# A change to a kernel

A Trainium2 kernel in raw Bass. Each change is traced through the code before it is run; then its result is given, and at the end why.

## The inputs

From the reference program:

~~~python
D_MODEL = 1024
BATCH = 1
SEQ = 256
DEPTH = 2
DEC_BATCH = 8
DEC_SEQ = 8
PAST_LEN = 2048
PAGE_SIZE = 128
D_MIX = D_MODEL
D_A = D_MIX // 2
N_A = 64
H_A = D_A // N_A
D_B = D_MIX - D_A
H_B = 4
DK_B = D_B // H_B
R_W = 64
R_A = 64
R_G = 128
RWKV_COLS = 3 * D_A + R_W + R_A + R_G
MLSTM_COLS = 4 * D_B + 2 * H_B
IN_COLS = RWKV_COLS + MLSTM_COLS
RWKV_SPLITS = [D_A, 2 * D_A, 3 * D_A, 3 * D_A + R_W, 3 * D_A + R_W + R_A]
MLSTM_SPLITS = [2 * D_B, 3 * D_B, 4 * D_B, 4 * D_B + H_B]
CONV_W = 4
CHUNK = 64
D_FF = 2816
ALPHA = (2.0 * DEPTH) ** 0.25
BETA = (8.0 * DEPTH) ** -0.25
LN_EPS = 1e-5
GN_EPS = 64e-5
MH_EPS = 1e-6
kernel_name = 'hymba_rwkv7_mlstm_macaron_deepnorm_step'
~~~

The reference program's inputs, by name, type and shape:

~~~text
x_prompt: float32 [1, 256, 1024]
x_sample: float32 [8, 8, 1024]
state_shift: float32 [2, 8, 1792]
state_wkv: float32 [2, 8, 8, 64, 64]
state_conv: float32 [2, 8, 3, 1024]
state_C: float32 [2, 8, 4, 128, 128]
state_n: float32 [2, 8, 4, 128]
state_m: float32 [2, 8, 4]
ffn1_wg: float32 [2, 1024, 2816]
ffn1_wu: float32 [2, 1024, 2816]
ffn1_wd: float32 [2, 2816, 1024]
ln1_g: float32 [2, 1024]
ln1_b: float32 [2, 1024]
w_in: float32 [2, 1024, 3848]
mu_shift: float32 [2, 1792]
w0: float32 [2, 512]
w2: float32 [2, 64, 512]
a0: float32 [2, 512]
a2: float32 [2, 64, 512]
g2: float32 [2, 128, 512]
k_k: float32 [2, 512]
k_a: float32 [2, 512]
r_k: float32 [2, 8, 64]
gn_g: float32 [2, 512]
gn_b: float32 [2, 512]
conv_w: float32 [2, 4, 1024]
conv_b: float32 [2, 1024]
i_bias: float32 [2, 4]
f_bias: float32 [2, 4]
mh_g: float32 [2, 512]
w_out: float32 [2, 1024, 1024]
ln2_g: float32 [2, 1024]
ln2_b: float32 [2, 1024]
ffn2_wg: float32 [2, 1024, 2816]
ffn2_wu: float32 [2, 1024, 2816]
ffn2_wd: float32 [2, 2816, 1024]
ln3_g: float32 [2, 1024]
ln3_b: float32 [2, 1024]
~~~

## The kernel

This version passes the check below. Parts that the changes do not touch are left out, as marked.

~~~python
import math
from contextlib import ExitStack
import concourse.bass as bass
from concourse import mybir
ALU = mybir.AluOpType
ACT = mybir.ActivationFunctionType
F32 = mybir.dt.float32
F32R = mybir.dt.float32r
AX_X = mybir.AxisListType.X
P = 128
NEG = -1e30
E_HALF = math.exp(-0.5)
class Signal:
    def __init__(self, sem, n, head=0):
        self.sem, self.n, self.head = sem, n, head
    def by(self, L, k):
        return L * self.n + (self.head + k)
def hymba_kernel(nc, I, O):
    DEPTH, DM, FF = I["ffn1_wg"].shape
# ... lines 20 to 22 left out
    T = TP + TS
    HA, NA = I["state_wkv"].shape[2:4]
    HB, DK = I["state_C"].shape[2:4]
    CW = I["conv_w"].shape[1]
    DA, DB = HA * NA, HB * DK
# ... lines 28 to 32 left out
    KT = DM // P
    NFF = FF // P
    CH = 64
    NPC = TP // CH
    NCH = NPC + 1
    NJ = DA // P
    NRW = 3 * NJ + 2
    NQK = 2 * DB // P
    NIN = NQK + 2 * HB + NRW
    RCOLS = I["mu_shift"].shape[1]
    GCOL = RCOLS + 4 * DB
    LEAD = CW - 1
    SEG = LEAD + ST
    S0C = LEAD + TP
    W = S0C + SB * SEG
# ... lines 48 to 50 left out
    RS = 4
    NUP, NDN = 2 * NFF, NFF // 2
    FFN = NUP + 2 * NDN
    U1 = 0
    WI = U1 + FFN
    WO = WI + NIN
    U2 = WO + KT
    NPOS = U2 + FFN
    LOOK = 3
# ... lines 60 to 66 left out
    with ExitStack() as ctx:
        def sb(name, shape, dt=F32):
            return ctx.enter_context(nc.sbuf_tensor(name, shape, dt))
        def signal(name, n, head=0):
            return Signal(ctx.enter_context(nc.semaphore(name)), n, head)
        raw = sb("raw", [P, RS, KT * P])
        with ExitStack() as rings:
# ... lines 74 to 80 stand in the diff
        spare = sb("spare", [P, 2 * KT * T])
        z = sb("z", [P, KT, T])
        ident = sb("ident", [P, P])
        ones = sb("ones", [P, P])
        means = sb("means", [P, P])
        headones = sb("headones", [P, P])
# ... lines 87 to 101 left out
        V_CW = V_CB + NQK
        NV1 = V_CW + CW * NQK
        V_LN = NV1
        NV2 = 6 * KT
        vec = sb("vec", [P, NV1 + NV2])
# ... lines 107 to 113 stand in the diff
            n = math.prod(dims)
            assert at + n <= of.shape[1], (at, dims)
            v = of[0:rows, at:at + n]
            if len(dims) == 1:
                return v
            names = " ".join(f"d{i}" for i in range(len(dims)))
            return v.rearrange(f"p ({names}) -> p {names}", **{f"d{i}": d for i, d in enumerate(dims)})
        FB = 16000 + RCOLS + 2 * DB
        silu = area(FB, 2, T)
# ... lines 123 to 128 stand in the diff
        hist_shift = area(16000, P, rows=SB * NRW)
        hist_conv = area(16000 + P, 2, P, rows=HALF)
        xrows = area(OPEN, NTT, DM)
# ... lines 132 to 178 left out
        slot = lambda c: (c + 1) % NCH
# ... lines 180 to 209 left out
        PART = [slice(q * CH, (q + 1) * CH) for q in range(2)]
        bank = [ctx.enter_context(nc.psum_tensor(f"bank{i}", [P, 512], F32)) for i in range(8)]
        raw_in = [signal(f"raw_in{s}", 0) for s in range(RS)]
        hi_ready = signal("hi_ready", NPOS)
        lo_ready = signal("lo_ready", NPOS)
        used = signal("used", NPOS)
# ... lines 216 to 222 left out
        x_ready = signal("x_ready", 3 * KT)
        silu_ready = signal("silu_ready", 2 * NFF)
        up_done = signal("up_done", 2 * NFF, 2)
        hl_done = signal("hl_done", 2 * NFF, 2)
        z_ready = signal("z_ready", 3 * KT)
        sq_ready = signal("sq_ready", 3 * KT)
        group_ready = signal("group_ready", 3)
        stats_ready = signal("stats_ready", 3)
        msq_ready = signal("msq_ready", 3)
# ... lines 232 to 237 stand in the diff
        vec_turned = signal("vec_turned", 1)
        vec_ready = signal("vec_ready", 1)
        hist_in = signal("hist_in", 48)
# ... lines 241 to 254 left out
        m_out = signal("m_out", 32)
# ... lines 256 to 296 left out
        n_out = signal("n_out", 48)
# ... lines 298 to 328 left out
        wkv_left = signal("wkv_left", 32)
# ... lines 330 to 357 left out
        def bcast(ap, dim, n):
            sh = list(ap.shape)
            sh[dim] = n
            return ap.broadcast_to(sh)
# ... lines 362 to 369 left out
        def heads4(b, at=0):
# ... lines 371 to 1524 left out
        def memory_term(pool, L, j):
            own = bcast(bmask[:, :].rearrange("p (b o) -> p b o", o=1), 2, NA)
            for q in range(2):
                src = bcast(bkt[NPC][:, j, q:q + 1, :], 1, SB)
                last = pool.tensor_tensor(bktm[j][q], src, own, ALU.mult)
            last.then_inc(memory_terms.sem, 1)
        def pool_mixers(pool, L):
# ... lines 1532 to 1595 left out
            dma(lay(O["p_n"]).rearrange("l b h d -> (l b h) d"), nrow[0:HB, :]).then_inc(n_out.sem, 16)
            dma(lay(O["s_n"]).rearrange("l b h d -> (l b h) d"), nrow[HB:HB + SB * HB, :]).then_inc(n_out.sem, 16)
            pool.wait_ge(sw_ready.sem, sw_ready.by(L, NJ + 1))
            carry(pool)
            dma(lay(O["p_wkv"]).rearrange("l b (j q) v k -> (q v) (l b j) k", q=2), pwkv_out[:, :, :]).then_inc(
                wkv_left.sem, 16)
            dma(lay(O["s_wkv"]).rearrange("l b (j q) v k -> (q v) (l b j) k", q=2),
                wkv_out[:, :, :, :].rearrange("p b j k -> p (b j) k")).then_inc(wkv_left.sem, 16)
        def slot_of(L, p):
            return (L * NPOS + p) % RS
        def each(eng, first, count, body):
            turns = count // RS
            if turns > 1:
                with eng.Fori(0, turns) as i:
                    for u in range(RS):
                        body(first + u, i)
            else:
                for u in range(RS * turns):
                    body(first + u, 0)
            for u in range(RS * turns, count):
                body(first + u, 0)
# ... lines 1617 to 1622 stand in the diff
                   I["x_sample"].rearrange("b t d -> (b t) d")]
            for n, (_, rows) in enumerate(TT):
                sp.dma_start(xrows[0:rows, n, :], tok[n]).then_inc(rows_in[n].sem, 16)
            for L in range(DEPTH):
                def load(p, i, src):
                    slot = slot_of(L, p)
                    dst = raw[:, slot, :].rearrange("p (k n) -> p k n", n=src.shape[-1])
                    if L or p >= RS:
                        sp.wait_ge(lo_ready.sem, lo_ready.by(L, RS * i + p - RS + 1))
                    sp.dma_start(dst, src).then_inc(raw_in[slot].sem, 16)
                def columns(w, col, n=P):
                    return w[bass.ds(L, 1), :, bass.ds(col, n)].rearrange("l (k p) n -> p (l k) n", p=P)
                def ffn(base, wg, wu, wd):
                    def up(p, i):
                        d = p - base
                        src = columns(wg if d % 2 == 0 else wu, (i * (RS // 2) + d // 2) * P)
                        load(p, i, src)
# ... lines 1640 to 1642 left out
                    for half in range(2):
                        first = base + NUP + half * NDN
                        def down(p, i):
                            src = wd[bass.ds(L, 1), bass.ds((i * RS + (p - first)) * 2 * P, 2 * P),
# ... lines 1647 to 1681 left out
        def three_passes(pe, out, slot, at, hi, lo, start, stop):
            w_hi, w_lo = whi[:, slot, at:at + P], wlo[:, slot, at:at + P]
            pe.matmul(out, w_hi, hi, start=start, stop=False)
            pe.matmul(out, w_hi, lo, start=False, stop=False)
            return pe.matmul(out, w_lo, hi, start=False, stop=stop)
        @block.tensor
        def _(pe):
            pe.wait_ge(ident_ready.sem, 1)
            for n, (at, rows) in enumerate(TT):
                pe.wait_ge(rows_in[n].sem, 16)
                for k in range(KT):
                    mm = pe.transpose(bank[k][:, at:at + rows], xrows[0:rows, n, k * P:(k + 1) * P],
# ... lines 1694 to 1696 left out
            for L in range(DEPTH):
# ... lines 1698 to 1702 left out
                def early_chunk(p, out):
# ... lines 1704 to 1708 left out
                    last.then_inc(used.sem, 1)
                def first_chunks(base, which, outs):
                    for n in range(LOOK):
                        pe.wait_ge(lo_ready.sem, lo_ready.by(L, base + n + 1))
                    before = KT * (which - 1)
                    for k in range(KT + 1):
                        if k < KT:
                            pe.wait_ge(xh_ready.sem, xh_ready.by(L, before + k + 1))
                            for n in range(LOOK):
                                slot = slot_of(L, base + n)
                                for w in (whi, wlo):
                                    pe.matmul(outs[n], w[:, slot, k * P:(k + 1) * P], xh[:, k, :],
                                              start=(k == 0 and w is whi), stop=False)
                        if k:
                            pe.wait_ge(x_ready.sem, x_ready.by(L, before + k))
                            for n in range(LOOK):
                                last = pe.matmul(outs[n], whi[:, slot_of(L, base + n), (k - 1) * P:k * P],
# ... lines 1726 to 1731 stand in the diff
                    order = [*range(NJ, KT), *range(NJ)]
                    for n in range(LOOK):
                        pe.wait_ge(lo_ready.sem, lo_ready.by(L, WO + n + 1))
                    for k in order:
                        if k < NJ:
                            pe.wait_ge(ya_split.sem, ya_split.by(L, k + 1))
                        for n in range(LOOK):
                            last = three_passes(pe, bank[WO_BANKS[n]][:, 0:T], slot_of(L, WO + n), k * P, xh[:, k, :],
                                                xl[:, k, :], k == order[0], k == order[-1])
                            if k == order[-1]:
                                last.then_inc(used.sem, 1)
                def ln_sums_of_group(which):
                    pe.wait_ge(group_ready.sem, group_ready.by(L, which + 1))
                    for out, src in zip(LN_SUMS[which], (zsum, sqsum)):
                        pe.matmul(out[:, 0:T], means[:, :], src, start=True, stop=False)
                def ln_sums(which):
                    sums = LN_SUMS[which]
                    for o in range(GROUP[which], KT):
                        pe.wait_ge(z_ready.sem, z_ready.by(L, which * KT + o + 1))
                        pe.matmul(sums[0][:, 0:T], means[:, :], z[:, o, :], start=False, stop=(o == KT - 1))
                        pe.wait_ge(sq_ready.sem, sq_ready.by(L, which * KT + o + 1))
                        mm = pe.matmul(sums[1][:, 0:T], means[:, :], sq[:, o, :], start=False, stop=(o == KT - 1))
                    mm.then_inc(stats_ready.sem, 1)
                def ffn(base, f, which):
                    def up(p, i):
                        d = p - base
# ... lines 1758 to 1783 stand in the diff
                                pe.wait_ge(hl_done.sem, hl_done.by(L, f * NFF + 2 * RS * i + 2 * (p - first) + 2))
                            for k2 in range(2):
                                k = 2 * RS * i + 2 * (p - first) + k2
                                for o in range(4):
                                    hid = lambda t: (t[:, k, :] if isinstance(i, int) else
                                                     t[:, bass.ds(k, 1), :].rearrange("p k t -> p (k t)"))
                                    last = three_passes(
                                        pe, banks[o], slot_of(L, p), (4 * k2 + o) * P, hid(hh), hid(hl),
                                        p == first and k2 == 0, p == first + NDN - 1 and k2 == 1)
                            last.then_inc(used.sem, 1)
                        down(first, 0)
# ... lines 1795 to 1804 stand in the diff
                for i in range(2):
                    last = turn(pe, bank[7][:, i * HALF:(i + 1) * HALF], hist_conv[:, i, :])
                last.then_inc(hist_turned.sem, 1)
# ... lines 1808 to 1834 left out
                for p in range(WO + LOOK, WO + KT):
                    if p == WO + 3:
                        pe.wait_ge(sw_ready.sem, sw_ready.by(L, NJ + 1))
# ... lines 1838 to 1845 stand in the diff
                for half in range(2):
                    for k in range(4):
                        last = pe.transpose(bank[2 * n + half][0:rows, k * P:(k + 1) * P],
                                            x[:, 4 * half + k, at:at + rows], ident[:, :])
                    last.then_inc(end_turned.sem, 1)
        @block.scalar
        def _(act):
            act.wait_ge(ident_ready.sem, 1)
            act.activation(early, ident[0:1, 0:1], ACT.Copy)
            for L in range(DEPTH):
                def split_hi(p, i=0):
                    slot = slot_of(L, p)
                    act.wait_ge(raw_in[slot].sem, 16 * (i + (L * NPOS + p) // RS + 1))
                    if L or p >= RS:
                        act.wait_ge(used.sem, used.by(L, RS * i + p - RS + 1))
                    act.activation(whi[:, slot, :], raw[:, slot, :], ACT.Copy).then_inc(hi_ready.sem, 1)
                def squares(first, last, which):
# ... lines 1863 to 1876 stand in the diff
                        act.wait_ge(norm_ready.sem, norm_ready.by(L, which * KT + o + 1))
                        if not last_norm:
                            act.activation(xh[:, o, :], z[:, o, :], ACT.Identity,
                                           bias=vec[:, g0 + KT + o:g0 + KT + o + 1]).then_inc(xh_ready.sem, 1)
                    for o in range(KT):
                        act.activation(x[:, o, :], z[:, o, :], ACT.Identity,
                                       bias=vec[:, g0 + KT + o:g0 + KT + o + 1]).then_inc(xf_ready.sem, 1)
                def ffn(base, f, which, follow):
                    def up(p, i):
                        split_hi(p + LOOK, i)
                        d = p - base
                        if d % 2:
                            pair = (RS // 2) * i + d // 2
                            act.wait_ge(used.sem, used.by(L, RS * i + p))
# ... lines 1891 to 1909 stand in the diff
                        act.activation(xh[:, k, :], x[:, k, :], ACT.Copy).then_inc(x0_hi.sem, 1)
                        if k in (3, 6):
                            split_hi(k // 3 - 1)
                    split_hi(2)
# ... lines 1914 to 1943 left out
                        second_exponents(act, L)
                    if t == 24:
                        copy_gate_columns(act, L)
# ... lines 1947 to 1958 stand in the diff
                act.activation(xrows[0:rows, n, 4 * P:8 * P], bank[2 * n + 1][0:rows, :], ACT.Copy).then_inc(
                    end_high.sem, 1)
        @block.vector
        def _(dve):
            dve.nop().then_inc(up_done.sem, 2)
            dve.nop().then_inc(hl_done.sem, 2)
# ... lines 1965 to 1967 left out
            for L in range(DEPTH):
                def split_lo(p, i=0):
                    slot = slot_of(L, p)
                    dve.wait_ge(hi_ready.sem, hi_ready.by(L, RS * i + p + 1))
                    dve.tensor_tensor(wlo[:, slot, :], raw[:, slot, :], whi[:, slot, :].bitcast(F32),
                                      ALU.subtract).then_inc(lo_ready.sem, 1)
                def residual(first, last, which, c, b0, done):
                    dve.wait_ge(xf_ready.sem, xf_ready.by(L, which * KT))
                    for o in range(first, last):
                        dve.wait_ge(used.sem, used.by(L, done(o)))
# ... lines 1978 to 1991 stand in the diff
                        dve.tensor_tensor(z[:, o:o + 2, :], z[:, o:o + 2, :],
                                          bcast(mean.rearrange("p (k t) -> p k t", k=1), 1, 2), ALU.subtract)
                    dve.drain()
                    dve.wait_ge(rstd_ready.sem, rstd_ready.by(L, which + 1))
                    g0 = V_LN + which * 2 * KT
                    last_norm = L == DEPTH - 1 and which == 2
                    def low(o):
                        dve.wait_ge(xh_ready.sem, xh_ready.by(L, which * KT + o + 1))
                        dve.scalar_tensor_tensor(out=xl[:, o, :], in0=z[:, o, :],
                                                 scalar=vec[:, g0 + KT + o:g0 + KT + o + 1],
                                                 in1=xh[:, o, :].bitcast(F32), op0=ALU.add,
                                                 op1=ALU.subtract).then_inc(x_ready.sem, 1)
                    for o in range(KT):
                        dve.scalar_tensor_tensor(out=z[:, o, :], in0=z[:, o, :], scalar=vec[:, g0 + o:g0 + o + 1],
                                                 in1=rstd, op0=ALU.mult, op1=ALU.mult).then_inc(norm_ready.sem, 1)
                        if o + 6 < KT:
                            dve.tensor_tensor(z[:, o + 6, :], z[:, o + 6, :], mean, ALU.subtract)
                        dve.drain()
                        if o and not last_norm:
                            low(o - 1)
                    if not last_norm:
                        low(KT - 1)
                def ffn(base, f, which, follow):
                    def up(p, i):
                        split_lo(p + LOOK, i)
                        d = p - base
                        if d % 2:
                            s = (d // 2) % 2
                            pair = f * NFF + (RS // 2) * i + d // 2
# ... lines 2021 to 2047 stand in the diff
                ffn(U1, 0, 0, range(WI, WI + LOOK))
                presets(dve, L)
                for t in range(NIN):
                    if t + LOOK < NIN:
                        split_lo(WI + t + LOOK)
# ... lines 2053 to 2083 left out
                vector_mixers(dve, L, split_lo)
                def mixed(p):
                    residual(p, p + 1, 1, 1.0 / ALPHA, WO_BANKS[p % 4], lambda o: WO + o + 1)
                split_lo(WO + LOOK)
                for p in range(LOOK):
# ... lines 2089 to 2098 stand in the diff
                dve.tensor_copy(xrows[0:rows, n, 0:4 * P], bank[2 * n][0:rows, :]).then_inc(end_low.sem, 1)
        @block.gpsimd
        def _(pool):
            make_identity(pool)
            for k in range(KT):
                pool.wait_ge(x0_hi.sem, k + 1)
                pool.tensor_tensor(xl[:, k, :], x[:, k, :], xh[:, k, :].bitcast(F32), ALU.subtract).then_inc(
                    x0_low.sem, 1)
            for L in range(DEPTH):
                start_layer(pool, L)
# ... lines 2109 to 2115 stand in the diff
                    with pool.Fori(0, NFF // 2) as i:
                        one(0, i)
                        one(1, i)
                def group_sums(which):
                    for o in range(1, GROUP[which]):
# ... lines 2121 to 2125 left out
                    last.then_inc(group_ready.sem, 1)
# ... lines 2127 to 2131 left out
                pool.wait_ge(xf_ready.sem, xf_ready.by(L, KT))
# ... lines 2133 to 2144 left out
def kernel(**inputs):
# ... lines 2146 to 2154 left out
    for name, like in _OUTS:
# ... lines 2156 to 2158 left out
        outs[name] = nc.dram_tensor(f"out_{name}", shape, F32, kind="ExternalOutput").ap()
# ... lines 2160 to 2162 left out
~~~

## The check

Each version is built for the chip and then run in the instruction-level simulator with its race detector on. The run must end, and the outputs must be finite and agree with the reference within bounds. A version can fail by a data race, a semaphore race, a deadlock, NaN or inf, wrong values, a read of memory that it has not written, or a refusal by the build. The simulator fills memory that was never written with NaN and refuses most reads of bytes that still belong to an earlier tile.

## Change 1, to the kernel above

~~~diff
--- before.py
+++ after.py
@@ -74,7 +74,10 @@
             whi = rings.enter_context(nc.sbuf_tensor("whi", [P, RS, KT * P], F32R))
             wlo = rings.enter_context(nc.sbuf_tensor("wlo", [P, RS, KT * P], F32R))
         ring = sb("ring", [P, 2 * RS * KT * P])
-        x = sb("x", [P, KT, T])
+        with ExitStack() as unscaled:
+            rhi = unscaled.enter_context(nc.sbuf_tensor("rhi", [P, KT, T + 2], F32R))
+        xwide = sb("x", [P, KT, T + 2])
+        x = xwide[:, :, 0:T]
         with ExitStack() as split:
             xh = split.enter_context(nc.sbuf_tensor("xh", [P, KT, T], F32R))
             xl = split.enter_context(nc.sbuf_tensor("xl", [P, KT, T], F32R))
@@ -107,7 +110,9 @@
         with ExitStack() as hidden:
             hh = hidden.enter_context(nc.sbuf_tensor("hh", [P, NFF, T], F32R))
             hl = hidden.enter_context(nc.sbuf_tensor("hl", [P, NFF, T], F32R))
-        SCW = 27840
+            between = hidden.enter_context(nc.sbuf_tensor("between", [P, 24256 - 2 * NFF * T], F32))
+            rlo = hidden.enter_context(nc.sbuf_tensor("rlo", [P, KT, T + 2], F32R))
+        SCW = 27824
         scratch = sb("scratch", [P, SCW])
         OPEN = 2 * NFF * T
         def area(at, *dims, rows=P, of=scratch):
@@ -123,6 +128,9 @@
         hval = area(FB + 2 * T, 2, T)
         sq = area(FB + 4 * T, KT, T)
         mean, var, rstd, zsum, sqsum = (area(FB + (4 + KT + i) * T, T) for i in range(5))
+        assert FB + (9 + KT) * T <= 24256
+        scaled_g, scaled_u = (area(16384 + i * T, T) for i in range(2))
+        edge = area(16384 + 2 * T, RS, 2)
         vrow1 = area(OPEN, P)
         vrow2 = area(OPEN + P, P)
         HALF = SB * LEAD * NQK // 2
@@ -232,6 +240,11 @@
         var_ready = signal("var_ready", 3)
         rstd_ready = signal("rstd_ready", 3)
         norm_ready = signal("norm_ready", 3 * KT)
+        gb_hi = signal("gb_hi", 0)
+        gb_lo = signal("gb_lo", 0)
+        edge_ready = signal("edge_ready", 0)
+        scaled_ready = signal("scaled_ready", 0)
+        hh_ready = signal("hh_ready", 0)
         xh_ready = signal("xh_ready", 3 * KT)
         xf_ready = signal("xf_ready", 3 * KT)
         vrows_in = signal("vrows_in", 16 * 17)
@@ -1617,6 +1630,16 @@
         LN_SUMS = [(bank[4], bank[5]), (bank[0], bank[1]), (bank[4], bank[5])]
         WO_BANKS = (5, 7, 6, 4)
         GROUP = (4, KT - 1, 4)
+        RAW = {(0, 1): 0, (1, 0): 1, (1, 1): 2}
+        RAW_BANKS = (5, 7, 6)
+        RAW_SUMS = (bank[4], bank[0])
+        def bank_of(L, f, d):
+            return bank[RAW_BANKS[d]] if (L, f) in RAW and d < LOOK else bank[d % RS]
+        def sums_of(L, which):
+            return RAW_SUMS if which == 1 or (which == 2 and L + 1 < DEPTH) else LN_SUMS[which]
+        def gain_and_bias(which):
+            g0 = V_LN + which * 2 * KT
+            return vec[:, g0:g0 + 2 * KT].rearrange("p (s k) -> p k s", s=2)
         @block.sync
         def _(sp):
             tok = [I["x_prompt"][0, 0:P, :], I["x_prompt"][0, P:2 * P, :],
@@ -1726,6 +1749,46 @@
                                                  xl[:, k - 1, :], start=False, stop=(k == KT))
                                 if k == KT:
                                     last.then_inc(used.sem, 1)
+                def raw_chunks(base, f):
+                    which = 2 * f - 1
+                    before = KT * which
+                    for n in range(LOOK):
+                        pe.wait_ge(lo_ready.sem, lo_ready.by(L, base + n + 1))
+                    pe.wait_ge(z_ready.sem, z_ready.by(L, before + (KT - 1 if f else 4)))
+                    pe.wait_ge(gb_hi.sem, RAW[L, f] + 1)
+                    pe.wait_ge(gb_lo.sem, RAW[L, f] + 1)
+                    for k in range(KT + 1):
+                        if k == 4:
+                            pe.wait_ge(z_ready.sem, z_ready.by(L, before + KT))
+                            pe.wait_ge(group_ready.sem, group_ready.by(L, which + 1))
+                            for out, src in zip(RAW_SUMS, (zsum, sqsum)):
+                                pe.matmul(out[:, 0:T], means[:, :], src, start=True, stop=False)
+                            for o in range(GROUP[which], KT):
+                                pe.matmul(RAW_SUMS[0][:, 0:T], means[:, :], z[:, o, :], start=False, stop=(o == KT - 1))
+                                pe.wait_ge(sq_ready.sem, sq_ready.by(L, before + o + 1))
+                                mm = pe.matmul(RAW_SUMS[1][:, 0:T], means[:, :], sq[:, o, :], start=False,
+                                               stop=(o == KT - 1))
+                            mm.then_inc(stats_ready.sem, 1)
+                        if k < KT:
+                            pe.wait_ge(xh_ready.sem, xh_ready.by(L, before + k + 1))
+                            for n in range(LOOK):
+                                slot = slot_of(L, base + n)
+                                for w in (whi, wlo):
+                                    pe.matmul(bank_of(L, f, n)[:, 0:T + 2], w[:, slot, k * P:(k + 1) * P], rhi[:, k, :],
+                                              start=(k == 0 and w is whi), stop=False)
+                        if k:
+                            pe.wait_ge(x_ready.sem, x_ready.by(L, before + k))
+                            for n in range(LOOK):
+                                last = pe.matmul(bank_of(L, f, n)[:, 0:T + 2],
+                                                 whi[:, slot_of(L, base + n), (k - 1) * P:k * P],
+                                                 rlo[:, k - 1, :], start=False, stop=(k == KT))
+                                if k == KT:
+                                    last.then_inc(used.sem, 1)
+                def chunk_of_raw(p, i, out):
+                    pe.wait_ge(lo_ready.sem, lo_ready.by(L, RS * i + p + 1))
+                    for k in range(KT):
+                        last = three_passes(pe, out, slot_of(L, p), k * P, rhi[:, k, :], rlo[:, k, :], k == 0, k == KT - 1)
+                    last.then_inc(used.sem, 1)
                 def first_mixes():
                     pe.wait_ge(sw_ready.sem, sw_ready.by(L, NJ))
                     pe.wait_ge(yb_split.sem, yb_split.by(L, 1))
@@ -1758,26 +1821,39 @@
                         if d % 2 == 0:
                             pe.wait_ge(up_done.sem, up_done.by(L, f * NFF + (RS // 2) * i + d // 2 - 1))
                         chunk_of_columns(p, i, bank[d % RS][:, 0:T])
+                    def up_raw(p, i):
+                        d = p - base
+                        if d % 2 == 0:
+                            pe.wait_ge(up_done.sem, up_done.by(L, f * NFF + (RS // 2) * i + d // 2 - 1))
+                        chunk_of_raw(p, i, bank[d % RS][:, 0:T + 2])
                     pe.wait_ge(up_done.sem, up_done.by(L, f * NFF))
-                    if L == 0 and f == 0:
+                    if (L, f) in RAW:
+                        raw_chunks(base, f)
+                        for d in range(LOOK, 2 * RS):
+                            if d == RS:
+                                pe.wait_ge(var_ready.sem, var_ready.by(L, 2 * f))
+                            if d == 2 * RS - 1:
+                                pe.wait_ge(up_done.sem, up_done.by(L, f * NFF + 2))
+                            chunk_of_raw(base + d, 0, bank[d % RS][:, 0:T + 2])
+                        each(pe, base + 2 * RS, NUP - 2 * RS, up_raw)
+                    else:
                         early_chunk(base, bank[0][:, 0:T])
-                        for p in range(base + 1, base + LOOK):
+                        for p in range(base + 1, base + RS):
                             up(p, 0)
-                    else:
-                        first_chunks(base, 2 * f, [bank[n][:, 0:T] for n in range(LOOK)])
-                    up(base + LOOK, 0)
-                    each(pe, base + RS, NUP - RS, up)
+                        each(pe, base + RS, NUP - RS, up)
                     if f == 0:
                         pe.wait_ge(vrows_in.sem, vrows_in.by(L, 16 * 17))
-                        pe.transpose(bank[7][:, 0:NV1], vrow1[0:NV1, :], ident[0:NV1, 0:NV1])
-                        pe.transpose(bank[7][:, NV1:NV1 + NV2], vrow2[0:NV2, :],
+                        pe.wait_ge(up_done.sem, up_done.by(L, NFF - 1))
+                        pe.transpose(bank[0][:, 0:NV1], vrow1[0:NV1, :], ident[0:NV1, 0:NV1])
+                        pe.transpose(bank[0][:, NV1:NV1 + NV2], vrow2[0:NV2, :],
                                      ident[0:NV2, 0:NV2]).then_inc(vec_turned.sem, 1)
-                        pe.wait_ge(vec_ready.sem, vec_ready.by(L, 1))
                     for half in range(2):
                         first = base + NUP + half * NDN
                         banks = [bank[4 * (1 - half) + o][:, 0:T] for o in range(4)]
                         if half:
                             pe.wait_ge(up_done.sem, up_done.by(L, (f + 1) * NFF))
+                            if f == 0:
+                                pe.wait_ge(vec_ready.sem, vec_ready.by(L, 1))
                         def down(p, i, c=None):
                             pe.wait_ge(lo_ready.sem, lo_ready.by(L, RS * i + p + 1))
                             if half == 0:
@@ -1795,10 +1871,12 @@
                         each(pe, first + 1, 2 * RS, down)
                         if half:
                             pe.wait_ge(consts.sem, 1)
-                            ln_sums_of_group(which)
+                            if (L, which) != (0, 2):
+                                ln_sums_of_group(which)
                         down(first + 2 * RS + 1, 0)
                         down(first + 2 * RS + 2, 0)
-                    ln_sums(which)
+                    if (L, which) != (0, 2):
+                        ln_sums(which)
                 ffn(U1, 0, 0)
                 pe.wait_ge(hist_in.sem, hist_in.by(L, 48))
                 turn(pe, bank[6][:, 0:SB * NRW], hist_shift[:, :])
@@ -1838,8 +1916,6 @@
                     if p - WO >= 4:
                         pe.wait_ge(z_ready.sem, z_ready.by(L, KT + p - WO - 3))
                     chunk_of_columns(p, 0, bank[WO_BANKS[(p - WO) % 4]][:, 0:T])
-                ln_sums_of_group(1)
-                ln_sums(1)
                 ffn(U2, 1, 2)
             pe.wait_ge(xf_ready.sem, DEPTH * 3 * KT)
             for n, (at, rows) in enumerate(TT):
@@ -1863,14 +1939,24 @@
                     for o in range(first, last):
                         act.wait_ge(z_ready.sem, z_ready.by(L, which * KT + o + 1))
                         act.activation(sq[:, o, :], z[:, o, :], ACT.Square).then_inc(sq_ready.sem, 1)
-                def layer_norm(which):
+                def gain_and_bias_hi(which):
+                    act.activation(rhi[:, :, T:T + 2], gain_and_bias(which), ACT.Copy).then_inc(gb_hi.sem, 1)
+                def raw_hi(first, last, which):
+                    g0 = V_LN + which * 2 * KT
+                    for o in range(first, last):
+                        act.wait_ge(z_ready.sem, z_ready.by(L, which * KT + o + 1))
+                        act.activation(rhi[:, o, 0:T], z[:, o, :], ACT.Identity,
+                                       scale=vec[:, g0 + o:g0 + o + 1]).then_inc(xh_ready.sem, 1)
+                def root_of_variance(which):
                     act.activation(early, sq[0:1, 0, 0:1], ACT.Ln)
                     act.wait_ge(stats_ready.sem, stats_ready.by(L, which + 1))
-                    act.activation(rstd, LN_SUMS[which][0][:, 0:T], ACT.Square).then_inc(msq_ready.sem, 1)
+                    act.activation(rstd, sums_of(L, which)[0][:, 0:T], ACT.Square).then_inc(msq_ready.sem, 1)
                     act.wait_ge(var_ready.sem, var_ready.by(L, which + 1))
                     act.activation(rstd, var, ACT.Ln)
                     act.drain()
                     act.activation(rstd, rstd, ACT.Exp, scale=-0.5).then_inc(rstd_ready.sem, 1)
+                def layer_norm(which):
+                    root_of_variance(which)
                     g0 = V_LN + which * 2 * KT
                     last_norm = L == DEPTH - 1 and which == 2
                     for o in range(KT):
@@ -1891,19 +1977,76 @@
                             act.wait_ge(up_done.sem, up_done.by(L, f * NFF + pair - 1))
                             act.activation(silu[:, (d // 2) % 2, :], bank[(d - 1) % RS][:, 0:T], ACT.Silu).then_inc(
                                 silu_ready.sem, 1)
-                    for p in range(base, base + RS):
-                        up(p, 0)
-                    each(act, base + RS, NUP - RS, up)
-                    if f == 0:
+                    def hidden_hi(k, i=0):
+                        r = RAW[L, f]
+                        s = k % 2
+                        act.wait_ge(up_done.sem, up_done.by(L, f * NFF + (RS // 2) * i + k + 1))
+                        at = (hh[:, k, :] if isinstance(i, int) else
+                              hh[:, bass.ds((RS // 2) * i + k, 1), :].rearrange("p k t -> p (k t)"))
+                        act.activation(at, hval[:, s, :], ACT.Copy).then_inc(hh_ready.sem, 1)
+                    def up_raw(p, i):
+                        r = RAW[L, f]
+                        d = p - base
+                        if d:
+                            split_hi(p + LOOK, i)
+                        if d % 2:
+                            pair = (RS // 2) * i + d // 2
+                            act.wait_ge(scaled_ready.sem, r * NFF + pair + 1)
+                            act.wait_ge(up_done.sem, up_done.by(L, f * NFF + pair - 1))
+                            act.activation(silu[:, (d // 2) % 2, :], scaled_g, ACT.Silu,
+                                           bias=edge[:, (d - 1) % RS, 1:2]).then_inc(silu_ready.sem, 1)
+                            if d == 3 and f == 1:
+                                act.wait_ge(wkv_left.sem, wkv_left.by(L, 32))
+                                act.wait_ge(n_out.sem, n_out.by(L, 48))
+                                act.wait_ge(m_out.sem, m_out.by(L, 32))
+                            if d > 1:
+                                hidden_hi(d // 2 - 1, i)
+                        act.wait_ge(used.sem, used.by(L, RS * i + p + 1))
+                        act.activation(edge[:, d % RS, :], bank_of(L, f, d)[:, T:T + 2], ACT.Copy).then_inc(
+                            edge_ready.sem, 1)
+                    def normed(o):
+                        g0 = V_LN + (2 * f - 1) % 3 * 2 * KT
+                        act.wait_ge(norm_ready.sem, norm_ready.by(L, (2 * f - 1) * KT + o + 1))
+                        act.activation(x[:, o, :], z[:, o, :], ACT.Identity, bias=vec[:, g0 + KT + o:g0 + KT + o + 1],
+                                       scale=vec[:, g0 + o:g0 + o + 1]).then_inc(xf_ready.sem, 1)
+                    def vectors():
                         act.wait_ge(vec_turned.sem, vec_turned.by(L, 1))
-                        act.activation(vec[:, :], bank[7][:, 0:NV1 + NV2], ACT.Copy).then_inc(vec_ready.sem, 1)
-                    each(act, base + NUP + LOOK, NDN, split_hi)
+                        act.activation(vec[:, :], bank[0][:, 0:NV1 + NV2], ACT.Copy).then_inc(vec_ready.sem, 1)
+                    raw_next = (L, f) == (0, 1)
+                    if (L, f) in RAW:
+                        for p in range(base, base + RS):
+                            up_raw(p, 0)
+                        each(act, base + RS, NUP - RS, up_raw)
+                        hidden_hi(NFF - 1)
+                        act.wait_ge(used.sem, used.by(L, base + NUP))
+                        for n in range(NDN):
+                            split_hi(base + NUP + LOOK + n)
+                            if n < 4:
+                                normed(2 * n)
+                                normed(2 * n + 1)
+                            if n == 4 and f == 0:
+                                vectors()
+                    else:
+                        for p in range(base, base + RS):
+                            up(p, 0)
+                        each(act, base + RS, NUP - RS, up)
+                        vectors()
+                        each(act, base + NUP + LOOK, NDN, split_hi)
+                    if raw_next:
+                        gain_and_bias_hi(which)
                     squares(0, 4, which)
+                    if raw_next:
+                        raw_hi(0, 4, which)
                     each(act, base + NUP + NDN + LOOK, NDN - LOOK, split_hi)
                     for p in follow:
                         split_hi(p)
                     squares(4, KT, which)
-                    layer_norm(which)
+                    if raw_next:
+                        raw_hi(4, KT, which)
+                        split_hi(NPOS + LOOK)
+                        root_of_variance(which)
+                    else:
+                        layer_norm(which)
                 if L == 0:
                     for k in range(KT):
                         act.wait_ge(x0_ready.sem, k + 1)
@@ -1947,12 +2090,16 @@
                 scalar_mixers(act, L, split_hi)
                 split_hi(WO + LOOK)
                 split_hi(WO + LOOK + 1)
+                gain_and_bias_hi(1)
                 squares(0, LOOK, 1)
+                raw_hi(0, LOOK, 1)
                 split_hi(WO + LOOK + 2)
                 for p in range(LOOK, KT):
                     split_hi(WO + p + LOOK)
                     squares(p, p + 1, 1)
-                layer_norm(1)
+                    raw_hi(p, p + 1, 1)
+                split_hi(U2 + LOOK)
+                root_of_variance(1)
                 ffn(U2, 1, 2, range(NPOS, NPOS + LOOK) if L + 1 < DEPTH else [])
             for n, (_, rows) in enumerate(TT):
                 act.wait_ge(end_turned.sem, 2 * n + 2)
@@ -1978,14 +2125,33 @@
                         dve.scalar_tensor_tensor(out=z[:, o, :], in0=bank[b0 + (o - first) % 4][:, 0:T], scalar=c,
                                                  in1=x[:, o, :], op0=ALU.mult, op1=ALU.add).then_inc(
                             z_ready.sem, 1)
-                def layer_norm(which):
+                def variance(which):
                     eps = LN_EPS / ALPHA ** 2
-                    sums = [b[:, 0:T] for b in LN_SUMS[which]]
+                    sums = [b[:, 0:T] for b in sums_of(L, which)]
                     dve.wait_ge(msq_ready.sem, msq_ready.by(L, which + 1))
                     dve.scalar_tensor_tensor(out=var, in0=sums[1], scalar=eps, in1=rstd,
                                              op0=ALU.add, op1=ALU.subtract)
                     dve.drain()
                     dve.tensor_scalar(var, var, eps, None, ALU.max).then_inc(var_ready.sem, 1)
+                    return sums
+                def gain_and_bias_lo(which, r):
+                    dve.wait_ge(gb_hi.sem, r + 1)
+                    dve.tensor_tensor(rlo[:, :, T:T + 2], gain_and_bias(which), rhi[:, :, T:T + 2].bitcast(F32),
+                                      ALU.subtract).then_inc(gb_lo.sem, 1)
+                def raw_lo(first, last, which):
+                    g0 = V_LN + which * 2 * KT
+                    for o in range(first, last):
+                        dve.wait_ge(xh_ready.sem, xh_ready.by(L, which * KT + o + 1))
+                        dve.scalar_tensor_tensor(out=rlo[:, o, 0:T], in0=z[:, o, :], scalar=vec[:, g0 + o:g0 + o + 1],
+                                                 in1=rhi[:, o, 0:T].bitcast(F32), op0=ALU.mult,
+                                                 op1=ALU.subtract).then_inc(x_ready.sem, 1)
+                def mean_of_root(which):
+                    sums = variance(which)
+                    dve.wait_ge(rstd_ready.sem, rstd_ready.by(L, which + 1))
+                    dve.scalar_tensor_tensor(out=mean, in0=sums[0], scalar=-1.0, in1=rstd, op0=ALU.mult, op1=ALU.mult)
+                    dve.drain()
+                def layer_norm(which):
+                    sums = variance(which)
                     dve.tensor_copy(mean, sums[0])
                     dve.drain()
                     for o in range(0, KT - 2, 2):
@@ -2021,27 +2187,70 @@
                             dve.wait_ge(used.sem, used.by(L, RS * i + p + 1))
                             dve.wait_ge(silu_ready.sem, silu_ready.by(L, pair + 1))
                             dve.wait_ge(hl_done.sem, hl_done.by(L, pair - 1))
-                            if f == 1 and d == 1:
-                                dve.wait_ge(wkv_left.sem, wkv_left.by(L, 32))
-                                dve.wait_ge(n_out.sem, n_out.by(L, 48))
-                                dve.wait_ge(m_out.sem, m_out.by(L, 32))
                             k = (RS // 2) * i + d // 2
                             out = (hh[:, k, :] if isinstance(i, int) else
                                    hh[:, bass.ds(k, 1), :].rearrange("p k t -> p (k t)"))
                             dve.tensor_tensor(out, silu[:, s, :], bank[d % RS][:, 0:T], ALU.mult)
                             dve.tensor_tensor(hval[:, s, :], silu[:, s, :], bank[d % RS][:, 0:T], ALU.mult).then_inc(
                                 up_done.sem, 1)
-                    for p in range(base, base + RS):
-                        up(p, 0)
-                    each(dve, base + RS, NUP - RS, up)
+                    def up_raw(p, i):
+                        r = RAW[L, f]
+                        if p > base:
+                            split_lo(p + LOOK, i)
+                        d = p - base
+                        s = (d // 2) % 2
+                        pair = (RS // 2) * i + d // 2
+                        scaled = scaled_u if d % 2 else scaled_g
+                        dve.wait_ge(used.sem, used.by(L, RS * i + p + 1))
+                        dve.tensor_tensor(scaled, bank_of(L, f, d)[:, 0:T], rstd, ALU.mult)
+                        dve.wait_ge(edge_ready.sem, r * NUP + RS * i + d + 1)
+                        dve.drain()
+                        mm = dve.scalar_tensor_tensor(out=scaled, in0=mean, scalar=edge[:, d % RS, 0:1], in1=scaled,
+                                                      op0=ALU.mult, op1=ALU.add)
+                        if d % 2 == 0:
+                            mm.then_inc(scaled_ready.sem, 1)
+                        else:
+                            dve.wait_ge(silu_ready.sem, silu_ready.by(L, f * NFF + pair + 1))
+                            dve.wait_ge(hl_done.sem, hl_done.by(L, f * NFF + pair - 1))
+                            dve.drain()
+                            dve.scalar_tensor_tensor(out=hval[:, s, :], in0=scaled, scalar=edge[:, d % RS, 1:2],
+                                                     in1=silu[:, s, :], op0=ALU.add, op1=ALU.mult).then_inc(
+                                up_done.sem, 1)
+                    def normed(o):
+                        spread = lambda t: bcast(t.rearrange("p (k t) -> p k t", k=1), 1, 2)
+                        dve.tensor_tensor(z[:, o:o + 2, :], z[:, o:o + 2, :], spread(rstd), ALU.mult)
+                        dve.drain()
+                        dve.tensor_tensor(z[:, o:o + 2, :], z[:, o:o + 2, :], spread(mean), ALU.add).then_inc(
+                            norm_ready.sem, 2)
+                    raw_next = (L, f) == (0, 1)
                     c = 0.5 / ALPHA
-                    each(dve, base + NUP + LOOK, NDN, split_lo)
+                    if (L, f) in RAW:
+                        for p in range(base, base + RS):
+                            up_raw(p, 0)
+                        each(dve, base + RS, NUP - RS, up_raw)
+                        for n in range(NDN):
+                            split_lo(base + NUP + LOOK + n)
+                            if n < 4:
+                                normed(2 * n)
+                    else:
+                        for p in range(base, base + RS):
+                            up(p, 0)
+                        each(dve, base + RS, NUP - RS, up)
+                        each(dve, base + NUP + LOOK, NDN, split_lo)
                     residual(0, 4, which, c, 4, lambda o: base + NUP + NDN)
+                    if raw_next:
+                        gain_and_bias_lo(which, 1)
+                        raw_lo(0, 4, which)
                     each(dve, base + NUP + NDN + LOOK, NDN - LOOK, split_lo)
                     for p in follow:
                         split_lo(p)
                     residual(4, KT, which, c, 0, lambda o: base + FFN)
-                    layer_norm(which)
+                    if raw_next:
+                        raw_lo(4, KT, which)
+                        split_lo(NPOS + LOOK)
+                        mean_of_root(which)
+                    else:
+                        layer_norm(which)
                 if L == 0:
                     for p in range(LOOK):
                         split_lo(p)
@@ -2089,10 +2298,15 @@
                     mixed(p)
                 split_lo(WO + LOOK + 1)
                 split_lo(WO + LOOK + 2)
+                gain_and_bias_lo(1, RAW[L, 1])
+                raw_lo(0, LOOK - 1, 1)
                 for p in range(LOOK, KT):
+                    split_lo(WO + p + LOOK)
                     mixed(p)
-                    split_lo(WO + p + LOOK)
-                layer_norm(1)
+                    raw_lo(p - 1, p, 1)
+                raw_lo(KT - 1, KT, 1)
+                split_lo(U2 + LOOK)
+                mean_of_root(1)
                 ffn(U2, 1, 2, range(NPOS, NPOS + LOOK) if L + 1 < DEPTH else [])
             for n, (_, rows) in enumerate(TT):
                 dve.wait_ge(end_turned.sem, 2 * n + 1)
@@ -2109,7 +2323,10 @@
                 def hidden_lo(f):
                     def one(k, i):
                         pair = f * NFF + k + 2 * i
-                        pool.wait_ge(up_done.sem, up_done.by(L, pair + 1))
+                        if (L, f) in RAW:
+                            pool.wait_ge(hh_ready.sem, RAW[L, f] * NFF + k + 2 * i + 1)
+                        else:
+                            pool.wait_ge(up_done.sem, up_done.by(L, pair + 1))
                         at = lambda t: (t[:, bass.ds(k + 2 * i, 1), :].rearrange("p k t -> p (k t)"))
                         pool.tensor_tensor(at(hl), hval[:, k % 2, :], at(hh).bitcast(F32), ALU.subtract).then_inc(
                             hl_done.sem, 1)
~~~

### Trace

1. The hunks in order.
   - SBUF: `rhi` [P,8,322] is freed under `xwide`, and `x` is a view of it. `between` and `rlo` sit under `scratch`, and SCW goes 27840→27824.
   - Scratch: `scaled_g`, `scaled_u` and `edge` start at 16384.
   - Five new semaphores: `gb_hi`, `gb_lo`, `edge_ready`, `scaled_ready`, `hh_ready`.
   - Helpers: `RAW`, `RAW_BANKS` (5,7,6), `RAW_SUMS` (banks 4, 0).
   - TensorE: `raw_chunks`, `chunk_of_raw`, `up_raw`; the vector turn moves from bank 7 to bank 0; some `ln_sums` calls go.
   - ScalarE: gain/bias hi, `raw_hi`, `root_of_variance`, `hidden_hi`, `up_raw`, `normed`, and three output waits moved here.
   - VectorE: the low halves, `mean_of_root`, `up_raw`, `normed`; `split_lo` now precedes `mixed`.
   - GpSimd: waits on `hh_ready` in the RAW cases.

2. Space. T = 256+64 = 320, KT = 8, NFF = 22. `x` grows by 8·2 = 16 floats and SCW drops by 16, so the sum is unchanged. FB = 16000+1792+1024 = 18816, and FB+17·320 = 24256, so the assert holds with equality. `rlo` covers scratch 24256..26832, below 27824. `edge` covers 17024..17032. What the mixers keep above 24256, and near 16384, is in left-out lines.

3. Does `rhi` destroy a live `x`? `raw_hi` waits `z_ready` for o, and that increment is on the residual that reads `x[:, o, :]`. The gain/bias columns 320 and 321 are outside `x`. `normed` rewrites `x` after `used.by(L, base + NUP)`, when all up matmuls have read `rhi`. DVE's `rhi` reads reach ScalarE through `x_ready`, TensorE and `used`. The aliasing is ordered.

4. Split positions. NPOS = 66+30+8+66 = 170 and U2 = 104. The early `split_hi(U2 + LOOK)` is position 107 and waits `used` 104, which all WO chunks supply. `up_raw` skips d = 0, so the next is base+4. NUP trips reach base+46, NDN = 11 reach base+57, and eight more reach base+65. For layer 0, position 173 waits `used` 170, reached after the last down chunk. No position is doubled or missed.

5. WO reorder: can `split_lo` before `mixed(p)` block? `split_lo(WO+p+3)` needs `split_hi`, which waits `used` WO+p. ScalarE reaches it after `squares(p-1)`, fed by `mixed(p-1)`. `raw_lo(p-1)` needs `raw_hi(p-1)`, issued before. `gb_hi` counts 1, 2, 3 match RAW 0, 1, 2. There is no cycle.

6. `raw_chunks`. For (1,0), which = -1, so `z_ready.by(1,-4)` = 20: four residuals of layer 0's last norm, hence banks 4–7 read. For f = 1 the wait is 7 residuals; banks 5, 7, 6 were last read at o = 4, 5, 6. Banks 4 and 0 are touched at k = 4 after `z_ready` 8. Output width 322 fits a 512-column bank. d = 4 enters bank 0 after `var_ready.by(L,2f)`, whose producer follows DVE's read of the sum. d = 7 enters bank 3 after two pairs. These writes are ordered.

7. Buffers in `up_raw`. Is `edge[0]` overwritten at d = 4 too early? At d = 3 ScalarE waited `scaled_ready` 2, DVE's d = 2, after pair 0's reads. `scaled_g` is rewritten after `silu_ready` of its pair. The silu bias reading ScalarE's own `edge` is guarded by `scaled_ready`, which follows DVE's wait on `edge_ready`. Index `r*NUP + RS*i + d + 1` at d = 7, i = 9 is r·44+44. `hval` slots turn over after `hl_done`, itself after `hh_ready`. All close.

8. Moved output waits. `wkv_left`, `n_out` and `m_out` were waited by DVE before hh and `hval`; ScalarE now waits at d = 3, before `hidden_hi(0)`. DVE writes `hval` at d = 1 (19456..20096) and `scaled_g` at d = 0 without them. Whether those DMAs read these bytes is decided in left-out lines. Neighbouring `silu` and `sq` were already written before the waits, which speaks mildly for safety but proves nothing.

9. Vector turn. `up_done.by(L, NFF-1)` covers pairs 0..20, so d = 40 has left bank 0. `vec_ready` is waited before half 1 writes banks 0..3. For (1,0), `vectors()` comes at n = 4, after all eight `normed` calls read the old gains. The algebra also holds: `mean` becomes −mean·rstd, edge column 0 is W·g and column 1 is W·b, and normed x is g·(z·rstd−mean·rstd)+b.

10. Same-bank readers. For each d in `up_raw`, ScalarE runs `act.wait_ge(used.sem, used.by(L, RS * i + p + 1))` and then reads `bank_of(L, f, d)[:, T:T + 2]`. DVE waits the same count and then runs `dve.tensor_tensor(scaled, bank_of(L, f, d)[:, 0:T], rstd, ALU.mult)`. At d = 0 both read bank 5; at d = 3, bank 3; at d = 43, bank 3. Does `edge_ready` order them? DVE waits it only after issuing the bank read. Does `scaled_ready` order them? It guards the silu before ScalarE's copy at odd d and concerns the previous even chunk. Nothing makes either reader follow the other.

11. Is a pair of reads a fault? The Trainium skill's PSUM page says two different engines on one bank × quadrant at once raise PSUM_COLLISION, ScalarE read with VectorE read included, also at disjoint columns. Disjoint columns 0..319 and 320..321 therefore do not help. Elsewhere the printed code keeps the engines apart: old `up` has silu on bank (d−1)%4 and the product on d%4; the end copies use banks 2n and 2n+1; the variance read follows `msq_ready`.

12. Weighing. Slots, counts, aliases and algebra close. The scratch overlaps are undecidable here. The unordered same-bank reads of step 10 recur on all 44 chunks of each RAW ffn and are met at the first one, layer 0's second ffn. A bank-conflict report there is the likeliest failure; if the checker counts only pairs with a write, the version would probably pass.

Verdict before the run: it fails with a data race (chance of passing: 45 in 100).

### Result

The version failed with a data race.

~~~text
PsumBankConflict: PSUM bank conflict (core 0): Activation READ(bank5) and the earlier DVE READ(bank5) both use PSUM bank 5, partitions 0-31, and nothing orders them: the earlier instruction is DVE instruction #514 and engine Activation is only synchronized with DVE instructions through #512.
Prior Instruction I-13144 : DVE TensorTensor wait:S[used]>=105 out=[dt.float32@scratch_set+16384:[[27824, 128], [1, 320]]] in=[dt.float32@bank5_set:[[512, 128], [1, 320]], dt.float32@scratch_set+23296:[[27824, 128], [1, 320]]] op=AluOpType.mult 
Current Instruction I-10914 : ACT Activation wait:S[used]>=105 out=[dt.float32@scratch_set+17024:[[27824, 128], [1, 2]]] in=[dt.float32@bank5_set+320:[[512, 128], [1, 2]], 0, 1, 0] func=ActivationFunctionType.Copy  update:S[edge_ready]++1
~~~

## Trying a fix

Step 10 found this fault. At d = 0 of layer 0's second ffn, Activation I-10914 reads bank 5, columns 320..321, unordered after DVE I-13144's read of columns 0..319. Both wait only `used` >= 105; DVE's `edge_ready` wait must precede its bank read.

~~~diff
--- before.py
+++ after.py
@@ -2203,6 +2203,6 @@
                         scaled = scaled_u if d % 2 else scaled_g
                         dve.wait_ge(used.sem, used.by(L, RS * i + p + 1))
+                        dve.wait_ge(edge_ready.sem, r * NUP + RS * i + d + 1)
                         dve.tensor_tensor(scaled, bank_of(L, f, d)[:, 0:T], rstd, ALU.mult)
-                        dve.wait_ge(edge_ready.sem, r * NUP + RS * i + d + 1)
                         dve.drain()
                         mm = dve.scalar_tensor_tensor(out=scaled, in0=mean, scalar=edge[:, d % RS, 0:1], in1=scaled,
~~~

ScalarE's copy now precedes DVE's read on all 44 chunks of each RAW ffn. The `edge_ready` count is unchanged. No cycle arises: at odd d ScalarE needs only DVE's earlier chunks, and the moved wait passes over no increment. The drain still separates the two writes of `scaled`. The remaining risk is what the first fault may have hidden: output DMAs reading `hval` bytes, or later left-out uses of the scratch. A pass is more likely than not. Chance of passing: 72 in 100.

The patched version failed with a data race.

~~~text
RaceCondition: Single-core race (core 0)
WRITE(vec) without proper synchronization with prior op READ(vec) which is Activation instruction #802, but this WRITE is only synchronized with Activation instructions through #801.
Prior Instruction I-11305 : ACT Activation wait:S[norm_ready]>=23 out=[dt.float32@x_set+1932:[[2576, 128], [1, 320]]] in=[dt.float32@z_set+1920:[[2560, 128], [1, 320]], dt.float32@vec_set+132:[[134, 128], [1, 1]], dt.float32@vec_set+124:[[134, 128], [1, 1]], 0] func=ActivationFunctionType.Identity  update:S[xf_ready]++1
Current Instruction I-11312 : ACT Activation wait:S[vec_turned]>=2 out=[dt.float32@vec_set:[[134, 128], [1, 134]]] in=[dt.float32@bank0_set:[[512, 128], [1, 134]], 0, 1, 0] func=ActivationFunctionType.Copy  update:S[vec_ready]++1
~~~

### A second try, on top of the first

The first fault is gone: its cause and patch were right, and the run now shows a race that it hid. I-11305 is ScalarE's `normed(6)` in layer 1's first ffn: `norm_ready` >= 24-8+6+1 = 23, `x` offset 6·322 = 1932, vec columns 124 and 132. I-11312 is the copy in `vectors()`, which rewrites all 134 columns. It waits only `vec_turned` >= 2, on a TensorE turn that does not depend on `normed`. The split at n = 4 orders ScalarE only through #801, while `normed(6)` is #802 and `normed(7)` follows it. Step 9 took program order as enough. The change's `normed` calls before `vectors()` set this off. The copy has to follow the completion of those reads; a drain directly before it covers both and needs no new count.

~~~diff
--- before.py
+++ after.py
@@ -2012,4 +2012,5 @@
                     def vectors():
                         act.wait_ge(vec_turned.sem, vec_turned.by(L, 1))
+                        act.drain()
                         act.activation(vec[:, :], bank[0][:, 0:NV1 + NV2], ACT.Copy).then_inc(vec_ready.sem, 1)
                     raw_next = (L, f) == (0, 1)
~~~

The drain finishes every ScalarE read of `vec` before the copy, in both layers, as the drain before `Exp` does for `rstd`. It waits on no other engine, so no deadlock comes with it and no count moves. VectorE's `raw_lo` and gain reads are ordered through `x_ready`, `gb_lo` and `used`. Still unseen are the rest of layer 1, its mixers on the shared scratch and the values. A pass is likelier than a third fault. Chance of passing: 77 in 100.

The patched version passed the check.

The check reports neither fault, and the patch cures both; the patched version was not run on a chip. It gives up the overlap of VectorE's read with ScalarE's `edge` copy. The drain is superfluous in layer 0, where no `normed` precedes it. "The split at n = 4 orders ScalarE only through #801" is false: that split rests on the one at n = 0. `normed`'s `norm_ready` wait, behind `split_lo` at n = 3, reaches #801.

## Why change 1 failed

The rule for the banks is the same bank and quadrant, reads against reads included, by the message and by the Trainium skill's page on PSUM. The starting kernel gave the engines different banks, (d-1) % RS and d % RS. A chip could be harmed too, where the two reads overlap in time: that page measures such read pairs raising PSUM_COLLISION and mostly returning wrong data (this kernel was not run on one).

The second fault has its own rule: an overwrite by ScalarE must follow the completion of its own earlier reads too, for the check takes no order from issue order alone between two of its activations. `xf_ready` marks the completion of `normed`, but nothing that the copy in `vectors()` waits for follows the increments of `normed(6)` and `normed(7)`. In the starting kernel no `normed` stood there: layer 0's last norm made its reads before layer 1's whole up pass, and the copy came after it.

The trace in hindsight. The forecast was right. Steps 10 and 11 decided it and hold: a shared `used` wait orders nothing between the readers, and two reads count. The result settles step 12's doubt whether the checker counts pairs without a write: it does. Step 12's other branch is wrong: with such pairs ignored, the version would still have failed by the race on `vec`. Step 9 fell short: "after all eight `normed` calls" is only issue order on ScalarE, and the first try's run reported a race on `vec` there, which the trace had not named. Steps 2 and 8 leave scratch overlaps to left-out lines; the patched version passed without a report on them.

To carry over. When a change makes two engines access one PSUM bank and quadrant, reads included, check that one engine's access waits, directly or through others, for the completion of the other's; a shared wait on the matmul does not separate two reads, nor do disjoint columns. When it moves reads in front of an overwrite on the same engine, look between them for a wait that covers the completion of the reads, or for a drain, as well.
